# A change to a kernel

A Trainium2 kernel in raw Bass. Each change is traced through the code before it is run; then its result is given, and at the end why.

## The inputs

From the reference program:

~~~python
D_MODEL = 2048
BATCH = 1
SEQ = 256
DEPTH = 2
N_MIXERS = 2
N_HEADS = 16
HEAD_DIM = D_MODEL // N_HEADS
D_FF = 4 * D_MODEL
CONV_WIDTH = 3
Q_BLOCK = 128
N_ATTN_LAYERS = (DEPTH + 1) // 2
N_CONV_LAYERS = DEPTH // 2
N_MOD = 6
DEEPNORM_ALPHA = (2.0 * DEPTH) ** 0.25
DEEPNORM_BETA = (8.0 * DEPTH) ** -0.25
LN_EPS = 1e-5
MOD_INIT_SCALE = 0.1
kernel_name = "hybrid_stickbreak_shortconv_deepnorm_adaln"
_drawn_inputs = setup_inputs
def setup_inputs(seed: int = 0) -> dict:
    key = jax.random.key(seed)
    ks = jax.random.split(key, 20)
    d, f = D_MODEL, D_FF
    nrm = jax.random.normal
    x = nrm(ks[0], (BATCH, SEQ, d), jnp.float32)
    c = nrm(ks[1], (BATCH, d), jnp.float32)
    mod_w = nrm(ks[2], (DEPTH, d, N_MOD * d), jnp.float32) * (d ** -0.5) * MOD_INIT_SCALE
    mod_b = nrm(ks[3], (DEPTH, N_MOD * d), jnp.float32) * 0.01
    ln_g = 1.0 + 0.02 * nrm(ks[4], (DEPTH, 2, d), jnp.float32)
    ln_b = 0.02 * nrm(ks[5], (DEPTH, 2, d), jnp.float32)
    v_col_scale = jnp.concatenate([jnp.ones((2 * d,), jnp.float32),
                                   jnp.full((d,), DEEPNORM_BETA, jnp.float32)])
    attn_w_qkv = nrm(ks[6], (N_ATTN_LAYERS, d, 3 * d), jnp.float32) * (d ** -0.5) * v_col_scale
    attn_w_o = nrm(ks[7], (N_ATTN_LAYERS, d, d), jnp.float32) * (d ** -0.5) * DEEPNORM_BETA
    conv_w_in = nrm(ks[8], (N_CONV_LAYERS, d, 3 * d), jnp.float32) * (d ** -0.5)
    conv_w = nrm(ks[9], (N_CONV_LAYERS, CONV_WIDTH, d), jnp.float32) * (CONV_WIDTH ** -0.5)
    conv_b = nrm(ks[10], (N_CONV_LAYERS, d), jnp.float32) * 0.01
    conv_w_out = nrm(ks[11], (N_CONV_LAYERS, d, d), jnp.float32) * (d ** -0.5) * DEEPNORM_BETA
    mlp_w1 = nrm(ks[12], (DEPTH, d, f), jnp.float32) * (d ** -0.5) * DEEPNORM_BETA
    mlp_b1 = nrm(ks[13], (DEPTH, f), jnp.float32) * 0.01
    mlp_w2 = nrm(ks[14], (DEPTH, f, d), jnp.float32) * (f ** -0.5) * DEEPNORM_BETA
    mlp_b2 = nrm(ks[15], (DEPTH, d), jnp.float32) * 0.01
    return {"x": x, "c": c, "mod_w": mod_w, "mod_b": mod_b, "ln_g": ln_g, "ln_b": ln_b,
            "attn_w_qkv": attn_w_qkv, "attn_w_o": attn_w_o,
            "conv_w_in": conv_w_in, "conv_w": conv_w, "conv_b": conv_b, "conv_w_out": conv_w_out,
            "mlp_w1": mlp_w1, "mlp_b1": mlp_b1, "mlp_w2": mlp_w2, "mlp_b2": mlp_b2}
def setup_inputs(seed=0):
    import zlib
    import numpy as np
    out = dict(_drawn_inputs(seed))
    spreads = {}
    factors = {'mod_b': 5.646, 'conv_b': 8.0, 'mlp_b1': 8.0, 'mlp_b2': 5.372}
    for name, (base, spread) in spreads.items():
        noise = np.random.default_rng([zlib.crc32(name.encode()), seed]).standard_normal(out[name].shape)
        drawn = base * np.exp(spread * noise) if base else spread * noise
        out[name] = __import__('jax').numpy.asarray(drawn.astype(out[name].dtype))
    for name, factor in factors.items():
        out[name] = (out[name] * factor).astype(out[name].dtype)
    return out
~~~

## The kernel

This version passes the check below. Parts that the changes do not touch are left out, as marked.

~~~python
from contextlib import ExitStack
import numpy as np
import concourse.bass as bass
from concourse import mybir
F32 = mybir.dt.float32
F32R = mybir.dt.float32r
ALU = mybir.AluOpType
ACT = mybir.ActivationFunctionType
P = 128
CREDIT_RAW = 8
CREDIT_SPLIT = 4
CREDIT_BANKS = 2
# ... lines 13 to 15 left out
def build_trunk(nc, x, c, mod_w, mod_b, ln_g, ln_b, attn_w_qkv, attn_w_o,
                conv_w_in, conv_w, conv_b, conv_w_out, mlp_w1, mlp_b1, mlp_w2, mlp_b2, out):
    _, T, D = x.shape
    DEPTH = mod_w.shape[0]
    FF = mlp_w1.shape[2]
    KT = D // P
    TT = T // P
    HEADS = KT
    GC = 512
    GT = GC // P
    NCH = 8
# ... lines 27 to 29 left out
    SLOTS = 4
# ... lines 31 to 36 left out
    assert DEPTH == 2 and T == 2 * P and KT == 16 and conv_w.shape[1] == 3
    W_O = 3 * NG
    W_MLP = [W_O + NG, 0]
# ... lines 40 to 43 left out
    W_TAIL = [W_O, W_CIN - NG, W_COUT, W_END - NG]
# ... lines 45 to 53 left out
    LEADING = 6
    VISITS = ([(0, g, (0,)) for g in range(LEADING)] + [(0, g, (1,)) for g in range(LEADING)]
              + [(0, g, (0, 1)) for g in range(LEADING, QKV)]
# ... lines 57 to 59 left out
    N_VISITS = len(VISITS)
    QC = QKV * PART_CH
    BANK0 = N_VISITS - W_O
    def goes_on(v):
        return LEADING <= v < 2 * LEADING or QKV + LEADING <= v < N_VISITS
    MODT = UNITS * KT
    RING = 5
    WIDE = 2 * GC
# ... lines 68 to 87 left out
    def gates_split(b):
        return sum(is_gate(i) for i in range(b + 1))
    def reduced(b):
        return sum(not is_gate(i) for i in range(2, b + 1))
    def mods_written(b):
        return 2 * STARTS + sum(not is_gate(i) for i in range(STARTS, b + 1))
    def chained(i):
        if i < START_TILES:
            return i // PAIRS * PART_OPS + 2 * (i % PAIRS + 1)
        return 2 * PART_OPS + i - START_TILES + 1
    def tile_loaded(i):
        return 16 * sum(2 if s < START_TILES else 1 for s in range(i % RING, i + 1, RING))
    def block_chained(b):
        return PART_OPS * (b + 1) if b < 2 else chained(KT * b - 1)
    AHEAD = 4
    N_O, N_HEADS, N_MLP0 = W_O * NCH, W_O * NCH + SLOTS, W_MLP[0] * NCH
    FIRST_STEP = LEADING
    TILES_FIRST = START_TILES
# ... lines 106 to 111 stand in the diff
    TWO_TILES = (10, 13, 16, 18, 30, 36, 42, 48, 54, 60, 66, 71, 76, 81, 86, 90)
    NO_TILES = (19, 20, 21, 22, 23)
    def start_tile(n):
        return PAIRS + (n - 1) * PAIRS // (LEADING - 1)
    def tiles_early(n):
        if n < N_O:
            return 0 if n <= FIRST_STEP or n in NO_TILES else 2 if n in TWO_TILES else 1
        return int(n < N_HEADS + 20)
    TURN_BEHIND = {5: (0,), 6: (1,), 7: (2, 3)}
    H_HIGH_ORDER = [(0, 0), (0, 1), (0, 2), (1, 0), (1, 1), (0, 3), (1, 2), (1, 3)]
    H_LOW_ORDER = [(0, 0), (0, 1), (1, 0), (0, 2), (1, 1), (0, 3), (1, 2), (1, 3)]
    def h_highs(n, t, q):
        return n * TT * NG + H_HIGH_ORDER.index((t, q)) + 1
    def h_lows(n, t, q):
        return n * TT * NG + H_LOW_ORDER.index((t, q)) + 1
    TILES_OF = [tiles_early(n) for n in range(N_MLP0)]
    done = TILES_FIRST + N_HEAD_TILES + sum(TILES_OF)
    for n0, n1, unit in ((N_MLP0 + 8, W_TAIL[1] * NCH + 20, UNITS + SHIFT_F),
                         (W_CIN * NCH + 8, W_COUT * NCH + 20, UNITS + SCALE_F),
                         (W_MLP[1] * NCH + 12, W_MLP[1] * NCH + 160, UNITS + GATE_F)):
        first, last, free = done, block_of(unit) * KT, 0
        TILES_OF += [0] * (n0 - len(TILES_OF))
        while done < last:
            n, now = len(TILES_OF), 0
            wanted = first + (n - n0 + 1) * (last - first) / (n1 - n0)
            while n >= free and done + now < min(wanted, last) and now < 2:
                now += 1
                if (done + now) % KT == 0:
                    b = (done + now) // KT
# ... lines 141 to 143 left out
            done += now
# ... lines 145 to 156 left out
    ctx = ExitStack()
    with ctx:
        def sb(name, shape, dt=F32):
            return ctx.enter_context(nc.sbuf_tensor(name, shape, dt))
        def sem(name):
            return ctx.enter_context(nc.semaphore(name))
        with ExitStack() as early:
            q_t = early.enter_context(nc.sbuf_tensor("q_t", [P, KT, T], F32))
            k_t = early.enter_context(nc.sbuf_tensor("k_t", [P, KT, T], F32))
            v_tok = early.enter_context(nc.sbuf_tensor("v_tok", [P, TT, D], F32))
            early.enter_context(nc.sbuf_tensor("under_res", [P, TT, D], F32))
        with ExitStack() as early:
            early.enter_context(nc.sbuf_tensor("under_hid", [P, 2, KT, T], F32R))
            spare_high = early.enter_context(nc.sbuf_tensor("spare_high", [P, SPARES, CK, GC], F32R))
            spare_low = early.enter_context(nc.sbuf_tensor("spare_low", [P, SPARES, CK, GC], F32R))
        hid_high = sb("hid_high", [P, KT, T], F32R)
        hid_low = sb("hid_low", [P, KT, T], F32R)
        y = sb("y", [P, KT, T])
        res = sb("res", [P, TT, D])
        h_high = sb("h_high", [P, KT, T], F32R)
        h_low = sb("h_low", [P, KT, T], F32R)
        raw = sb("raw", [P, NCH, CK, GC])
        w_high = sb("w_high", [P, SLOTS, CK, GC], F32R)
        w_low = sb("w_low", [P, SLOTS, CK, GC], F32R)
        mod_raw = sb("mod_raw", [P, RING, WIDE])
# ... lines 182 to 187 stand in the diff
        soft = [sig_rows[:, i * ZC:(i + 1) * ZC] for i in range(2)]
        sp = [sig_rows[:, (2 + i) * ZC:(3 + i) * ZC] for i in range(3)]
        gate_high = sb("gate_high", [P, WIDE], F32R)
        with ExitStack() as before_heads:
            gate_low = before_heads.enter_context(nc.sbuf_tensor("gate_low", [P, WIDE], F32R))
        probs = sb("probs", [P, 3, ZC])
        vrow = sig_rows[:, 0:5 * P].rearrange("p (b n) -> p b n", b=5)
        vec = sb("vec", [P, V_ALL])
        mod = sb("mod", [P, DEPTH * MODT])
        cond = sb("cond", [P, 2, KT])
        coef = sb("coef", [P, LNS - 1, 3, KT])
        coef0 = sb("coef0", [P, KT])
# ... lines 200 to 206 stand in the diff
        roots = sb("roots", [P, TT, 3])
# ... lines 208 to 214 stand in the diff
        def turned_sums(b):
            return bank[4], bank[1 if b == HEADS_BLOCK else 7]
        c_ps = bank[5][:, 0:KT]
        def start_ps(v):
            return bank[2 * (v % 2)], bank[2 * (v % 2) + 1]
        def x_in_ps(k):
            return bank[5 + k % GT // 2][:, T * (k % 2):T * (k % 2 + 1)]
        def h0_pieces(b):
            if b == 0:
                return [(slice(k, k + 1), stage[:, 0, k:k + 1]) for k in range(GT // 2)]
            return [(start_tiles(b), stage[:, 0, GT // 2:GT] if b == 1 else stage[:, (b - 1) % 2])]
# ... lines 226 to 231 stand in the diff
        x_in = sem("x_in")
        gate_in = sem("gate_in")
        rows_in = sem("rows_in")
        y_in = sem("y_in")
        consts = sem("consts")
        raw_in = [sem(f"raw_in{j}") for j in range(NCH)]
        mod_in = [sem(f"mod_in{r}") for r in range(RING)]
        raw_used = sem("raw_used")
        high_done = sem("high_done")
        chunk_mult = sem("chunk_mult")
        banks_free = sem("banks_free")
        parts_out = sem("parts_out")
        post_done = sem("post_done")
        rows_done = sem("rows_done")
        half_mult = sem("half_mult")
        rows_turned = sem("rows_turned")
        pads = sem("pads")
        hidden_high = sem("hidden_high")
        squared = sem("squared")
        mod_chain = sem("mod_chain")
        gate_upper = sem("gate_upper")
        gate_split = sem("gate_split")
        mod_sums = sem("mod_sums")
        mod_reduced = sem("mod_reduced")
        mod_done = sem("mod_done")
        gate_done = sem("gate_done")
        turned = sem("turned")
        turned_out = sem("turned_out")
        cond_act = sem("cond_act")
        cond_dve = sem("cond_dve")
        coefs = sem("coefs")
        h_act = sem("h_act")
# ... lines 264 to 271 stand in the diff
        ln_tmp = sem("ln_tmp")
        ln_res = sem("ln_res")
        ln_stat = sem("ln_stat")
        ln_chain = sem("ln_chain")
        root_act = sem("root_act")
        xn_done = sem("xn_done")
        xn_turned = sem("xn_turned")
        x_free = sem("x_free")
        h_high_done = sem("h_high_done")
        h_done = sem("h_done")
        res_done = sem("res_done")
        pre_tmp = sem("pre_tmp")
        out_mean = sem("out_mean")
        out_done = sem("out_done")
        out_dma = sem("out_dma")
        qkv_rows = attn_w_qkv[0].rearrange("(k p) n -> p k n", p=P)
        wo_rows = attn_w_o[0].rearrange("(k p) n -> p k n", p=P)
        cin_rows = conv_w_in[0].rearrange("(k p) n -> p k n", p=P)
# ... lines 290 to 295 left out
        g_row, b_row = flat(q_t[:, KT // 2:KT, :]), flat(k_t[:, KT // 2:KT, :])
# ... lines 297 to 336 left out
        block = ctx.enter_context(nc.Block())
        @block.sync
        def _(sp_):
            mod_units = mod_rows[0].rearrange("p k (u n) -> p k u n", n=D)
            def weights(w):
                if w < W_MLP[0]:
                    return wo_rows, 0, (w - W_O) * GC
# ... lines 344 to 353 left out
            def load_chunk(n):
                if n < N_O:
# ... lines 356 to 365 left out
            def load_tiles(i0, i1):
                for i in range(i0, i1):
# ... lines 368 to 376 left out
                    elif b < QUARTERS:
# ... lines 378 to 388 left out
            for n in range(1, LEADING):
                load_tiles(start_tile(n), start_tile(n + 1))
                load_chunk(n)
            load_tiles(start_tile(LEADING), START_TILES)
# ... lines 393 to 395 left out
                    sp_.dma_start(res[:, :, GC:D], x_rows[:, :, GC:D]).then_inc(x_in, 16)
                m = n - 1 if n < QC - 1 else n - AHEAD
                if FIRST_STEP <= m and (n < QC - 1 or n >= QC - 2 + AHEAD):
                    load_tiles(TILE_AT[m], TILE_AT[m] + TILES_OF[m])
            heads0 = TILE_AT[N_HEADS] - N_HEAD_TILES
            for i in range(AHEAD):
                load_chunk(N_HEADS + AHEAD + i)
                load_tiles(heads0 + i * N_HEAD_TILES // AHEAD, heads0 + (i + 1) * N_HEAD_TILES // AHEAD)
            load_tiles(TILE_AT[N_HEADS], TILE_AT[N_HEADS + AHEAD])
            for n in range(N_HEADS + 2 * AHEAD, N_CHUNKS):
                load_chunk(n)
                load_tiles(TILE_AT[n - AHEAD], TILE_AT[n - AHEAD + 1])
            o_rows = out[0].rearrange("(t p) d -> p t d", p=P)
            for t in range(TT):
                for q in range(NG):
                    sp_.wait_ge(out_done, NG * t + q + 1)
                    sp_.dma_start(o_rows[:, t, cols(q)], res[:, t, cols(q)]).then_inc(out_dma, 16)
            sp_.wait_ge(out_dma, 16 * NG * TT)
# ... lines 414 to 438 stand in the diff
                ins.then_inc(coefs, 1)
                pool.wait_ge(coefs, n_coef[0])
            def coefficients(n):
                half = n % 2
                g = vec[:, V_LNG + n * KT:V_LNG + (n + 1) * KT]
                b = vec[:, V_LNB + n * KT:V_LNB + (n + 1) * KT]
                k = coef[:, n]
                nl = (n + 1) // 2
                sh = nl * MODT + (SHIFT_M if half else SHIFT_F) * KT
                sc = sh + KT
                step(pool.tensor_scalar(k[:, SC1], mod[:, sc:sc + KT], 1.0, 1.0, ALU.add, ALU.mult))
                step(pool.tensor_tensor(k[:, A_], k[:, SC1], g, ALU.mult))
                step(pool.tensor_tensor(k[:, B_], k[:, SC1], b, ALU.mult))
                step(pool.tensor_tensor(k[:, B_], k[:, B_], mod[:, sh:sh + KT], ALU.add))
            need = [SCALE_F, UNITS + SCALE_M, UNITS + SCALE_F]
            for n in range(LNS - 1):
                pool.wait_ge(mod_done, mods_written(block_of(need[n])))
                coefficients(n)
# ... lines 457 to 461 left out
        def _(act):
# ... lines 463 to 477 left out
            act.nop().then_inc(banks_free, CREDIT_BANKS)
            act.wait_ge(c_turned, 1)
            act.activation(cond[:, 0, :], c_ps, ACT.Exp, scale=-1.0).then_inc(cond_act, 1)
            act.wait_ge(turned, 5)
            act.activation(vec[:, 0:V_CW], bank[7][:, 0:V_CW], ACT.Copy).then_inc(turned_out, 1)
            act.activation(vec[:, V_CW:V_ALL], bank[6][:, 0:V_ALL - V_CW], ACT.Copy).then_inc(turned_out, 1)
# ... lines 484 to 493 left out
            def load_later(n, g):
                if g == 1:
                    load_gate(n + 1)
                elif n % 2 == 0 and g > 1:
                    load_y(n // 2, g - 2)
            def high(n):
                if n in GATE_AT:
                    b = GATE_AT[n]
                    act.wait_ge(mod_chain, block_chained(b))
                    if gates_split(b) > 1:
                        act.wait_ge(mod_sums, previous_gate(b) + 1)
                    act.activation(gate_high[:, :], mod_acc[:, b % 2, :], ACT.Copy).then_inc(gate_upper, 1)
                act.wait_ge(raw_in[n % NCH], n // NCH * 16 + 16)
                act.wait_ge(chunk_mult, free_after(n) + 1 + CREDIT_SPLIT)
                act.activation(chunk_slots(n)[0], raw[:, n % NCH], ACT.Copy).then_inc(high_done, 1)
            def highs(w, late=None, first=SLOTS):
                for j in range(first, NCH):
                    high(w * NCH + j)
                    if late and j == SLOTS:
                        late()
                for j in range(SLOTS):
                    high((w + 1) * NCH + j)
                act.wait_ge(chunk_mult, w * NCH + (CREDIT_SPLIT + NCH))
            def soft_log(s):
                e = soft[s % 2]
                act.wait_ge(att_z, s + 1)
                if s >= 2:
                    act.wait_ge(att_sp, s - 1)
                act.activation(e, z_ps[s % 4][:, 0:ZC], ACT.Abs).then_inc(att_act, 1)
                act.wait_ge(att_act, 2 * s + 1)
                act.activation(e, e, ACT.Exp, scale=-1.0).then_inc(att_act, 1)
                act.wait_ge(att_act, 2 * s + 2)
                act.activation(e, e, ACT.Ln, bias=1.0).then_inc(att_l, 1)
            def visit_banks(v):
                r, g, _ = VISITS[v]
                if g >= QK:
                    rows = v_tok[:, :, cols(g - QK)]
                    return [(start_ps(v)[t][:, :], rows[:, t, :]) for t in range(TT)]
                rows = flat((q_t, k_t)[g // NG][:, g % NG * GT:(g % NG + 1) * GT, :])
                return [(start_ps(v)[b][:, :], rows[:, b * 2 * T:(b + 1) * 2 * T]) for b in range(2)]
            def take_out(v):
                act.wait_ge(chunk_mult, LAST_CHUNK[v] + 1 + CREDIT_SPLIT)
                r, g, _ = VISITS[v]
                for src, dst in visit_banks(v):
                    ins = act.activation(dst, src, ACT.Copy,
                                         scale=ZSCALE if r == QUARTERS - 1 and g < NG else 1.0)
                ins.then_inc(parts_out if goes_on(v + 2) else banks_free, 1)
            def put_back(v):
                act.wait_ge(parts_out, sum(goes_on(u) for u in range(2, v + 1)))
                for dst, src in visit_banks(v):
                    ins = act.activation(dst, src, ACT.Copy)
                ins.then_inc(banks_free, 1)
            def make_h0(b):
                act.wait_ge(cond_dve, b + 4)
                act.wait_ge(turned, 5 + max(b, 1))
                for ks, rows in h0_pieces(b):
                    for t in range(ks.start, ks.stop):
                        act.activation(rows[:, t - ks.start, :], x_in_ps(t), ACT.Identity,
                                       scale=coef0[:, t:t + 1], bias=mod[:, t:t + 1]).then_inc(h_act, 1)
                    act.wait_ge(h_act, ks.stop)
                    act.activation(h_high[:, ks, :], rows, ACT.Copy).then_inc(h0_high, 1)
            visit_at = {n + SLOTS: v for v, n in LAST_CHUNK.items()}
# ... lines 556 to 566 stand in the diff
                    if goes_on(v + 2):
                        put_back(v + 2)
                if n == LEADING + 2:
                    make_h0(1)
                high(n)
                if n % QC == QC - 1 and n // QC + 1 < QUARTERS:
                    make_h0(n // QC + 2)
                if n == QC:
                    load_gate(0)
            def empty(par, dst):
                act.activation(dst(0), bank[2 * par][:, :], ACT.Copy)
                act.activation(dst(1), bank[2 * par + 1][:, :], ACT.Copy).then_inc(banks_free, 1)
            def copy_rows(par, dst):
                act.activation(dst[:, 0, :], bank[2 * par][:, :], ACT.Copy)
                act.activation(dst[:, 1, :], bank[2 * par + 1][:, :], ACT.Copy).then_inc(rows_done, 1)
# ... lines 582 to 595 stand in the diff
                output_high(o)
            def make_h(n, t, q):
                i = (n * TT + t) * NG + q
                act.wait_ge(xn_turned, i + 1)
                if t:
                    act.wait_ge(h_done, h_lows(n, 0, q))
                elif n:
                    act.wait_ge(h_done, h_lows(n - 1, 1, q))
                for m in range(GT):
                    k = q * GT + m
                    ins = act.activation(turned_h(q)[:, m, :], x_ps[i % NG][:, m * P:(m + 1) * P], ACT.Identity,
                                         scale=coef[:, n, A_, k:k + 1], bias=coef[:, n, B_, k:k + 1])
                ins.then_inc(x_free, 1)
            def make_h_high(n, t, q):
                act.wait_ge(x_free, (n * TT + t) * NG + q + 1)
                act.activation(h_high[:, q * GT:(q + 1) * GT, toks(t)], turned_h(q), ACT.Copy).then_inc(h_high_done, 1)
            def make_both(n, t, q):
                make_h(n, t, q)
                make_h_high(n, t, q)
            def root(n, t):
# ... lines 616 to 620 left out
                act.activation(r, r, ACT.Exp, scale=-0.5).then_inc(root_act, 1)
# ... lines 622 to 659 left out
            def turned_hidden(layer, f, g):
# ... lines 661 to 664 left out
                for m in range(GT):
                    at = f * KT + g * GT + b1 + m
                    ins = act.activation(feat[:, m, :], bank[2 * (g % 2) + m // 2][:, T * (m % 2):T * (m % 2 + 1)],
                                         ACT.Relu, bias=vec[:, at:at + 1])
                ins.then_inc(banks_free, 1)
                act.wait_ge(banks_free, w + BANK0 + CREDIT_BANKS + 1)
# ... lines 671 to 704 left out
        def _(dve):
# ... lines 706 to 714 left out
            def add_tiles(i0, i1):
                for i in range(i0, i1):
# ... lines 717 to 719 left out
                    if b == 0:
                        part, pair = divmod(i, PAIRS)
                        sums = [mod_acc[:, part, 0:GC], mod_acc[:, part, GC:WIDE]]
                        for a in range(2):
                            k = 2 * pair + a
                            if pair == 0:
                                dve.tensor_scalar(sums[a], rows[:, a * GC:(a + 1) * GC], cond[:, 1, k:k + 1], None,
                                                  ALU.mult).then_inc(mod_chain, 1)
                            else:
                                dve.wait_ge(mod_chain, chained(i - 1) - 1 + a)
                                dve.scalar_tensor_tensor(out=sums[a], in0=rows[:, a * GC:(a + 1) * GC],
                                                         scalar=cond[:, 1, k:k + 1], in1=sums[a],
                                                         op0=ALU.mult, op1=ALU.add).then_inc(mod_chain, 1)
                        if pair == PAIRS - 1:
                            dve.wait_ge(mod_chain, chained(i))
                            dve.tensor_tensor(sums[0], sums[0], sums[1], ALU.add).then_inc(mod_chain, 1)
# ... lines 736 to 743 left out
            def write_block(b):
                dve.wait_ge(mod_sums, b + 1)
                if not is_gate(b) and b > 1:
                    for i, ps in enumerate(turned_sums(b)):
                        dve.tensor_reduce(sums[:, i * GT:(i + 1) * GT], ps[:, :].rearrange("p (m n) -> p m n", m=GT),
                                          mybir.AxisListType.X, ALU.add).then_inc(mod_reduced, 1)
                    dve.wait_ge(mod_reduced, 2 * reduced(b))
                if b < STARTS:
# ... lines 752 to 754 left out
                    for part, unit in ((0, SHIFT_M), (1, SCALE_M)):
                        t = unit * KT + ks.start
                        dve.tensor_tensor(mod[:, t:t + n], (sums if b > 1 else mod_ps)[:, n * part:n * (part + 1)],
# ... lines 758 to 770 left out
                dve.tensor_tensor(mod[:, t:t + WT], sums[:, 0:WT], vec[:, V_MODB + t:V_MODB + t + WT],
# ... lines 772 to 782 left out
            def step(n):
                low(n)
                if n in GATE_AT:
                    b = GATE_AT[n]
                    dve.wait_ge(gate_upper, gates_split(b))
                    dve.tensor_tensor(gate_low[:, :], mod_acc[:, b % 2, :], gate_high[:, :].bitcast(F32), ALU.subtract
                                      ).then_inc(gate_split, 1)
                if n in WRITE_AFTER:
                    write_block(WRITE_AFTER[n])
                add_tiles(TILE_AT[n], TILE_AT[n] + TILES_OF[n])
                if n % QC == QC - 1 and n // QC + 1 < QUARTERS:
                    low_h0(n // QC + 2)
            def steps(w, between=None, late=None, late_at=SLOTS, each=None, first=SLOTS):
                for j in range(first, SLOTS + NCH):
                    if between and j == NCH:
                        between()
                    step(w * NCH + j)
                    if late and j == late_at:
                        late()
                    if each:
                        each(j - SLOTS)
            add_tiles(0, PAIRS)
            write_block(0)
            low(0)
            low_h0(0)
            for n in range(1, LEADING):
                add_tiles(start_tile(n), start_tile(n + 1))
                low(n)
            add_tiles(start_tile(LEADING), START_TILES)
            step(LEADING)
# ... lines 813 to 832 stand in the diff
                    softplus(s)
                if s == HEADS_WRITE:
                    write_block(HEADS_BLOCK)
                add_tiles(head_tile, head_tile + HEAD_TILES.get(s, 0))
                head_tile += HEAD_TILES.get(s, 0)
                o = s - 4
                if o < 0:
                    continue
                dve.wait_ge(att_hi, o + 1)
                dve.tensor_tensor(h_low[:, o, :], o_ps[o % 2], h_high[:, o, :].bitcast(F32),
                                  ALU.subtract).then_inc(att_lo, 1)
            def take(n, g, t):
                w = W_TAIL[n] + g
                if g == NG - 1 and t == 0:
                    dve.wait_ge(half_mult, n + 1)
                else:
                    dve.wait_ge(chunk_mult, w * NCH + CREDIT_SPLIT + NCH)
                dve.wait_ge(gate_done, 2 * HALVES * (n + 1))
                ins = dve.scalar_tensor_tensor(out=scaled[:, t, :], in0=gate_row[:, cols(g)], scalar=1.0,
                                               in1=bank[2 * (g % 2) + t][:, :], op0=ALU.add, op1=ALU.mult)
# ... lines 853 to 855 left out
                else:
                    ins.then_inc(banks_free, 1)
                    dve.wait_ge(banks_free, BANK0 + CREDIT_BANKS + w + 1)
# ... lines 859 to 908 left out
            def tail(n, before=None):
# ... lines 910 to 913 left out
                for j in range(SLOTS, NCH):
                    step(last + j)
# ... lines 916 to 922 left out
                step(after)
# ... lines 924 to 926 left out
                step(after + 1)
                step(after + 2)
# ... lines 929 to 935 left out
                step(after + 3)
# ... lines 937 to 939 left out
                step(after + 4)
                low_h(n, 0, 3)
                low_h(n, 1, 2)
                step(after + 5)
                step(after + 6)
                low_h(n, 1, 3)
                step(after + 7)
# ... lines 947 to 971 left out
            def down_group(layer, f, g):
# ... lines 973 to 976 left out
                for t in range(TT):
                    yt = y_tok[:, t, cols(g)]
                    ins = dve.tensor_tensor(yt, yt, bank[2 * (g % 2) + t][:, :], ALU.add)
                ins.then_inc(banks_free, 1)
# ... lines 981 to 989 left out
            def turned_conv(i):
# ... lines 991 to 993 left out
                dve.wait_ge(banks_free, w + BANK0 + CREDIT_BANKS + 1)
# ... lines 995 to 1007 left out
                dve.tensor_tensor(gated[:, :, 2:T + 2], feat, y[:, g * GT:(g + 1) * GT, :], ALU.mult
                                  ).then_inc(conv_step, 1)
                steps_ = 1 + 2 * GT
                for tap in (2, 1, 0):
                    for m in range(GT):
# ... lines 1013 to 1015 left out
                        src = gated[:, m, tap:tap + T]
# ... lines 1017 to 1047 left out
        def _(pe):
            pe.nop().then_inc(chunk_mult, CREDIT_SPLIT)
            pe.wait_ge(consts, 5)
# ... lines 1051 to 1055 left out
            for b, n in enumerate(rows):
                dst = bank[7 if b < 3 else 6]
                pe.transpose(dst[:, at[b]:at[b] + n], vrow[0:n, b, :], ident[0:n, 0:n]).then_inc(turned, 1)
# ... lines 1059 to 1070 left out
            def feature_row(dsts, k, wh, wl, first, last):
                for m in range(GT):
                    c = slice(m * P, (m + 1) * P)
                    dst = dsts[m // 2][:, T * (m % 2):T * (m % 2 + 1)]
                    pe.matmul(dst, wh[:, c], h_high[:, k, :], start=first and m % 2 == 0, stop=False,
                              skip_group_check=True)
                    pe.matmul(dst, wh[:, c], h_low[:, k, :], start=False, stop=False, skip_group_check=True)
                    ins = pe.matmul(dst, wl[:, c], h_high[:, k, :], start=False, stop=last,
                                    skip_group_check=True)
                return ins
            def token_row(par, t, k, wh, wl, high, low, first, last):
                dst, c = bank[2 * par + t][:, :], slice(t * P, (t + 1) * P)
                pe.matmul(dst, high[:, k, c], wh, start=first, stop=False, skip_group_check=True)
                pe.matmul(dst, high[:, k, c], wl, start=False, stop=False, skip_group_check=True)
                return pe.matmul(dst, low[:, k, c], wh, start=False, stop=last, skip_group_check=True)
            def turn(u, par, rows):
                pe.wait_ge(rows_done, u + 1)
                for m in range(GT):
                    for t in range(TT):
                        at = T * (m % 2) + P * t
                        ins = pe.transpose(bank[2 * par + m // 2][:, at:at + P], rows[:, t, m * P:(m + 1) * P],
                                           ident[:])
                ins.then_inc(rows_turned, 1)
            def sum_mod(b):
                acc = mod_acc[:, b % 2, :]
                if is_gate(b):
                    pe.wait_ge(gate_split, gates_split(b))
                else:
                    pe.wait_ge(mod_chain, block_chained(b))
                if is_gate(b):
                    for i in range(2):
                        pe.matmul(gate_ps[i][:, :], ones[:], gate_high[:, cols(i)], start=True, stop=False)
                        ins = pe.matmul(gate_ps[i][:, :], ones[:], gate_low[:, cols(i)], start=False, stop=True)
                elif b > 1:
                    for t in range(WT):
                        dst = turned_sums(b)[t // GT][:, t % GT * P:(t % GT + 1) * P]
                        ins = pe.transpose(dst, acc[:, t * P:(t + 1) * P], ident[:])
                else:
                    for t in range(WT // 2):
                        ins = pe.matmul(mod_ps[:, t:t + 1], acc[:, t * P:(t + 1) * P], ones[:, 0:1].bitcast(F32),
                                        start=True, stop=True)
                ins.then_inc(mod_sums, 1)
# ... lines 1113 to 1131 stand in the diff
                if jj == jjs[0]:
                    pe.wait_ge(banks_free, v + 1)
                pe.wait_ge(raw_used, CREDIT_RAW + n + 1)
                wh, wl = w_high[:, n % SLOTS], w_low[:, n % SLOTS]
                for kk in range(CK):
                    k = CK * jj + kk
                    pe.wait_ge(h0_done, k + 1 if r == 0 and jj == 0 else H0_PIECES[r + 1])
                    begins, ends = r == 0 and k == 0, k == GT - 1
                    if g < QK:
                        ins = feature_row(start_ps(v), r * GT + k, wh[:, kk, :], wl[:, kk, :], begins, ends)
                    else:
                        for t in range(TT):
                            ins = token_row(v % 2, t, r * GT + k, wh[:, kk, :], wl[:, kk, :], h_high, h_low,
                                            begins, ends)
                ins.then_inc(chunk_mult, 1)
                if n == LEADING - 2:
                    sum_mod(1)
# ... lines 1149 to 1158 stand in the diff
                for kk in range(CK):
                    for t in tiles:
                        k = CK * j + kk
                        ins = token_row(par, t, k, wh[:, kk, :], wl[:, kk, :], high, low, k == 0, k == KT - 1)
                return ins
            def group(w, par, high, low, ready=None, hook=None, hook_at=TURN_AFTER):
                pe.wait_ge(banks_free, w + BANK0 + 1)
                for j in range(NCH):
                    if ready:
                        ready(j)
                    chunk(w, par, j, range(TT), high, low).then_inc(chunk_mult, 1)
                    if hook and j == hook_at:
                        hook()
                    sum_after(w * NCH + j)
            def last_group(n, par, high, low, ready=None):
                w = W_TAIL[n] + NG - 1
                pe.wait_ge(banks_free, w + BANK0 + 1)
                alone = 0 if w == END else NCH - HELD
# ... lines 1177 to 1194 left out
                    if i >= NG:
                        pe.wait_ge(x_free, i - NG + 1)
                    for m in range(GT):
                        at = (q * GT + m) * P
                        ins = pe.transpose(x_ps[i % NG][:, m * P:(m + 1) * P], res[:, t, at:at + P], ident[:])
                    ins.then_inc(xn_turned, 1)
            def first_group(n):
                w = W_TAIL[n] + NG
                pe.wait_ge(banks_free, w + BANK0 + 1)
                for t in range(TT):
                    for j in range(SLOTS):
                        pe.wait_ge(h_done, h_lows(n, t, j * CK // GT))
                        ins = chunk(w, 0, j, (t,), h_high, h_low)
                        if t:
                            ins.then_inc(chunk_mult, 1)
                        elif j == SLOTS - 2:
                            turn_xn(n, 1, range(NG))
                for j in range(SLOTS, NCH):
# ... lines 1213 to 1244 stand in the diff
            def o_ready(j):
                pe.wait_ge(att_lo, CK * (j + 1))
            def o_ready_first(j):
                if j in (1, 2):
                    heads(STEPS - 3 + j)
                o_ready(j)
            def tail(n, high, low, ready, first_ready, before=None):
                w0 = W_TAIL[n]
                for g in range(NG - 1):
                    group(w0 + g, g % 2, high, low, ready if g else first_ready, None if g else before)
                last_group(n, (NG - 1) % 2, high, low, ready)
                if n < LNS - 1:
                    first_group(n)
            def mlp(layer):
                w0, s0, u0 = W_MLP[layer], S_MLP[layer], U_MLP[layer]
                for f in range(FC):
                    wf, sf, uf = w0 + f * (2 * NG), s0 + f * NG, u0 + f * NG
                    for g in range(NG):
# ... lines 1263 to 1297 left out
~~~

## The check

Each version is built for the chip and then run in the instruction-level simulator with its race detector on. The run must end, and the outputs must be finite and agree with the reference within bounds. A version can fail by a data race, a semaphore race, a deadlock, NaN or inf, wrong values, a read of memory that it has not written, or a refusal by the build. The simulator fills memory that was never written with NaN and refuses most reads of bytes that still belong to an earlier tile. The race detector takes semaphore waits and drains, with what follows from them, as order. Queue order serves between TensorE's matmuls and transposes, except in the row-tile case below; on another engine it does not order a compute instruction's write after an earlier compute instruction's read, whatever the distance. It also counts as data races, when nothing orders them, two engines on one PSUM bank and 32-partition quadrant, reads included; two matmuls from different row tiles of one tiling mode into one bank and quadrant; and two Pool instructions in which different Q7 cores both read or both write the same 16 partitions, the cores being counted from each operand's start partition. A wait on an engine's compute instruction covers its earlier compute instructions. Most reads of SBUF or PSUM bytes last written under another tensor's name are refused, padding included.

## Change 1, to the kernel above

~~~diff
--- before.py
+++ after.py
@@ -106,6 +106,9 @@
     X_LOAD, X_TURN = 9, 14
     HEAD_TILES = {s: 1 for s in range(3, 16)} | {16: 2, 17: 2, 18: 2, 19: 1}
     N_HEAD_TILES = sum(HEAD_TILES.values())
+    SCORES_AT = {N_O - 10: 0, N_O - 7: 1, N_O - 2: 2}
+    SOFT_AT = {N_O - 5: 0, N_O - 1: 1, N_O + SLOTS - 1: 2}
+    SOFTPLUS_AT = {N_O - 3: 0, N_O: 1, N_O + SLOTS - 1: 2}
     HEADS_BLOCK, HEADS_SUM, HEADS_WRITE = 8, 12, 14
     SUMS_AFTER = {18: 2, 38: 3, 52: 4, 69: 5, 82: 6, 92: 7, N_HEADS + 3: 9, N_HEADS + 20: 10}
     WRITE_AFTER = {20: 2, 42: 3, 56: 4, 73: 5, 86: 6, 96: 7, N_HEADS + 7: 9, N_HEADS + 26: 10}
@@ -182,6 +185,8 @@
         mod_acc = sb("mod_acc", [P, 2, WIDE])
         gate_row = sb("gate_row", [P, D])
         stage = sb("stage", [P, 2, GT, T])
+        with ExitStack() as before_tails:
+            masked = before_tails.enter_context(nc.sbuf_tensor("masked", [P, P], F32R))
         gated = sb("gated", [P, GT, T + 2])
         ZC = T + P
         sig_rows = stage[:, :, :, :].rearrange("p a g t -> p (a g t)")
@@ -200,7 +205,7 @@
         ident = sb("ident", [P, P])
         ones = sb("ones", [P, P], F32R)
         neg_ones = sb("neg_ones", [P, P])
-        neg_tri = sb("neg_tri", [P, P])
+        neg_tri = sb("neg_tri", [P, P], F32R)
         stats = sb("stats", [P, TT, NG, 6])
         sums = sb("sums", [P, WT])
         moments = sb("moments", [P, TT, 2])
@@ -208,7 +213,7 @@
         SC1, A_, B_ = range(3)
         bank = [ctx.enter_context(nc.psum_tensor(f"bank{i}", [P, 512], F32)) for i in range(8)]
         mod_ps = bank[4]
-        z_ps = [bank[5], bank[0], bank[6], bank[7]]
+        z_ps = [bank[5], bank[6], bank[7], bank[0]]
         o_ps = [bank[2][:, 0:T], bank[3][:, 0:T]]
         x_ps = [bank[5], bank[6], bank[7], bank[4]]
         gate_ps = [bank[4], bank[7]]
@@ -226,6 +231,7 @@
         H0_PIECES = [sum(len(h0_pieces(i)) for i in range(b + 1)) for b in range(STARTS)]
         LEAD = 3
         STEPS = HEADS + 3
+        MASK = 2.0 ** 100
         c_in = sem("c_in")
         c_turned = sem("c_turned")
         small_in = sem("small_in")
@@ -264,8 +270,8 @@
         h0_high = sem("h0_high")
         h0_done = sem("h0_done")
         att_z, att_act, att_l = sem("att_z"), sem("att_act"), sem("att_l")
-        att_sp, att_spm, att_cum = sem("att_sp"), sem("att_spm"), sem("att_cum")
-        att_a, att_am, att_o = sem("att_a"), sem("att_am"), sem("att_o")
+        att_sp, att_cum = sem("att_sp"), sem("att_cum")
+        att_a, att_o = sem("att_a"), sem("att_o")
         att_hi, att_lo = sem("att_hi"), sem("att_lo")
         conv_step = sem("conv_step")
         conv_c = sem("conv_c")
@@ -414,25 +420,18 @@
         @block.gpsimd
         def _(pool):
             pool.memset(ident[:], 0.0).then_inc(consts, 1)
-            pool.memset(neg_tri[:], -1.0).then_inc(consts, 1)
+            pool.memset(neg_tri[:].bitcast(F32), -1.0).then_inc(consts, 1)
             pool.memset(neg_ones[:], -1.0).then_inc(consts, 1)
             pool.memset(ones[:].bitcast(F32), 1.0).then_inc(consts, 1)
             pool.wait_ge(consts, 4)
             pool.affine_select(out=ident[:], in_=ident[:], compare_op=ALU.not_equal, fill=1.0, base=0,
                                pattern=[[-1, P]], channel_multiplier=1).then_inc(consts, 1)
-            pool.affine_select(out=neg_tri[:], in_=neg_tri[:], compare_op=ALU.is_ge, fill=0.0, base=0,
+            pool.affine_select(out=neg_tri[:], in_=neg_tri[:].bitcast(F32), compare_op=ALU.is_ge, fill=0.0, base=0,
                                pattern=[[-1, P]], channel_multiplier=1).then_inc(consts, 1)
-            def causal(t, done):
-                v = t.rearrange("p (b q) -> p b q", b=3)[:, 0:3:2, :]
-                pool.affine_select(out=v, in_=v, compare_op=ALU.is_gt, fill=0.0, base=0,
-                                   pattern=[[0, 2], [1, P]], channel_multiplier=-1).then_inc(done, 1)
-            for s in range(HEADS + 2):
-                if s < HEADS:
-                    pool.wait_ge(att_sp, s + 1)
-                    causal(sp[s % 3], att_spm)
-                if s >= 2:
-                    pool.wait_ge(att_a, s - 1)
-                    causal(probs[:, (s - 2) % 3, :], att_am)
+            pool.memset(masked[:].bitcast(F32), 0.0).then_inc(consts, 1)
+            pool.wait_ge(consts, 7)
+            pool.affine_select(out=masked[:], in_=masked[:].bitcast(F32), compare_op=ALU.not_equal, fill=MASK, base=0,
+                               pattern=[[-1, P]], channel_multiplier=1).then_inc(consts, 1)
             n_coef = [0]
             def step(ins):
                 n_coef[0] += 1
@@ -556,11 +555,8 @@
             high(0)
             make_h0(0)
             for n in range(1, N_O + SLOTS):
-                if n == N_O:
-                    soft_log(0)
-                elif n == N_O + SLOTS - 1:
-                    for s in range(1, LEAD):
-                        soft_log(s)
+                if n in SOFT_AT:
+                    soft_log(SOFT_AT[n])
                 if n in visit_at:
                     v = visit_at[n]
                     take_out(v)
@@ -582,14 +578,16 @@
             def output_high(o):
                 act.wait_ge(att_o, o + 1)
                 act.activation(h_high[:, o, :], o_ps[o % 2], ACT.Copy).then_inc(att_hi, 1)
-            for s in range(2, HEADS + 2):
-                if LEAD <= s < HEADS:
-                    soft_log(s)
-                a = s - 2
+            def attend(a):
                 act.wait_ge(att_cum, a + 1)
                 if a >= 3:
                     act.wait_ge(att_o, a - 2)
                 act.activation(probs[:, a % 3, :], z_ps[a % 4][:, 0:ZC], ACT.Exp).then_inc(att_a, 1)
+            attend(0)
+            for s in range(LEAD, HEADS + 2):
+                if s < HEADS:
+                    soft_log(s)
+                attend(s - 2)
                 if s >= 4:
                     output_high(s - 4)
             for o in range(HEADS - 2, HEADS):
@@ -813,20 +811,16 @@
             write_block(1)
             step(LEADING + 1)
             low_h0(1)
-            for n in range(LEADING + 2, N_O + 1):
-                step(n)
             def softplus(s):
                 dve.wait_ge(att_l, s + 1)
                 if s >= 3:
                     dve.wait_ge(att_cum, s - 2)
                 dve.scalar_tensor_tensor(out=sp[s % 3], in0=z_ps[s % 4][:, 0:ZC], scalar=0.0,
                                          in1=soft[s % 2], op0=ALU.max, op1=ALU.add).then_inc(att_sp, 1)
-            softplus(0)
-            for n in range(N_O + 1, N_O + SLOTS - 1):
+            for n in range(LEADING + 2, N_O + SLOTS):
                 step(n)
-            for s in range(1, LEAD):
-                softplus(s)
-            step(N_O + SLOTS - 1)
+                if n in SOFTPLUS_AT:
+                    softplus(SOFTPLUS_AT[n])
             head_tile = TILE_AT[N_HEADS] - N_HEAD_TILES
             for s in range(LEAD, STEPS + 1):
                 if s < HEADS:
@@ -1113,19 +1107,36 @@
             def sum_after(n):
                 if n in SUMS_AFTER:
                     sum_mod(SUMS_AFTER[n])
-            pe.wait_ge(consts, 6)
+            pe.wait_ge(consts, 8)
             def scores(s):
                 z = z_ps[s % 4]
                 if s >= 4:
                     pe.wait_ge(att_a, s - 3)
                 pe.matmul(z[:, 0:T], k_t[:, s, 0:P], q_t[:, s, :], start=True, stop=False,
                           skip_group_check=True)
-                pe.matmul(z[:, T:ZC], k_t[:, s, P:T], q_t[:, s, P:T], start=False, stop=True,
+                pe.matmul(z[:, T:ZC], k_t[:, s, P:T], q_t[:, s, P:T], start=False, stop=False,
+                          skip_group_check=True)
+                pe.matmul(z[:, 0:ZC].rearrange("p (b q) -> p b q", b=3)[:, 0:3:2, :], masked[:],
+                          neg_tri[:].unsqueeze(1).broadcast_to([P, 2, P]), start=False, stop=True,
                           skip_group_check=True).then_inc(att_z, 1)
-            def lead_scores():
-                pe.wait_ge(banks_free, BANK0 + CREDIT_BANKS + W_O - 1)
-                for s in range(1, LEAD):
-                    scores(s)
+            def sums(a):
+                z, m = z_ps[a % 4], sp[a % 3]
+                pe.wait_ge(att_sp, a + 1)
+                pe.matmul(z[:, 0:T], neg_tri[:].bitcast(F32), m[:, 0:T], start=False, stop=False, skip_group_check=True)
+                pe.matmul(z[:, P:T], neg_ones[:], m[:, T:ZC], start=False, stop=False, skip_group_check=True)
+                pe.matmul(z[:, T:ZC], neg_tri[:].bitcast(F32), m[:, T:ZC], start=False, stop=True,
+                          skip_group_check=True).then_inc(att_cum, 1)
+            def output(o):
+                dst = o_ps[o % 2]
+                if o == 0:
+                    pe.wait_ge(banks_free, BANK0 + CREDIT_BANKS + W_O)
+                pe.wait_ge(att_a, o + 1)
+                if o >= 2:
+                    pe.wait_ge(att_lo, o - 1)
+                pe.matmul(dst, v_tok[:, 0, o * P:(o + 1) * P], probs[:, o % 3, 0:T],
+                          start=True, stop=False, skip_group_check=True)
+                pe.matmul(dst[:, P:T], v_tok[:, 1, o * P:(o + 1) * P], probs[:, o % 3, T:ZC],
+                          start=False, stop=True, skip_group_check=True).then_inc(att_o, 1)
             sum_mod(0)
             for n, (v, jj) in enumerate(CHUNKS):
                 r, g, jjs = VISITS[v]
@@ -1149,10 +1160,12 @@
                 sum_after(n)
                 if n % QC == X_TURN and n // QC + 1 < QUARTERS:
                     turn_x(n // QC + 1)
-                if n == N_O - 5:
-                    scores(0)
-                elif n == N_O - 2:
-                    lead_scores()
+                if n in SCORES_AT:
+                    if SCORES_AT[n] == LEAD - 1:
+                        pe.wait_ge(mod_reduced, 2 * reduced(HEADS_BLOCK - 1))
+                    scores(SCORES_AT[n])
+            sums(0)
+            pe.wait_ge(banks_free, BANK0 + CREDIT_BANKS + W_O - 1)
             def chunk(w, par, j, tiles, high, low):
                 pe.wait_ge(raw_used, w * NCH + CREDIT_RAW + j + 1)
                 wh, wl = chunk_slots(w * NCH + j)
@@ -1213,32 +1226,13 @@
                     pe.wait_ge(h_done, h_lows(n, 1, j * CK // GT))
                     chunk(w, 0, j, range(TT), h_high, h_low).then_inc(chunk_mult, 1)
                     sum_after(w * NCH + j)
-            def sums(a):
-                z, m = z_ps[a % 4], sp[a % 3]
-                pe.wait_ge(att_spm, a + 1)
-                pe.matmul(z[:, 0:T], neg_tri[:], m[:, 0:T], start=False, stop=False, skip_group_check=True)
-                pe.matmul(z[:, P:T], neg_ones[:], m[:, T:ZC], start=False, stop=False, skip_group_check=True)
-                pe.matmul(z[:, T:ZC], neg_tri[:], m[:, T:ZC], start=False, stop=True,
-                          skip_group_check=True).then_inc(att_cum, 1)
-            def output(o):
-                dst = o_ps[o % 2]
-                if o == 0:
-                    pe.wait_ge(banks_free, BANK0 + CREDIT_BANKS + W_O)
-                pe.wait_ge(att_am, o + 1)
-                if o >= 2:
-                    pe.wait_ge(att_lo, o - 1)
-                pe.matmul(dst, v_tok[:, 0, o * P:(o + 1) * P], probs[:, o % 3, 0:T],
-                          start=True, stop=False, skip_group_check=True)
-                pe.matmul(dst[:, P:T], v_tok[:, 1, o * P:(o + 1) * P], probs[:, o % 3, T:ZC],
-                          start=False, stop=True, skip_group_check=True).then_inc(att_o, 1)
             def heads(s):
-                if LEAD <= s < HEADS:
+                if s < HEADS:
                     scores(s)
-                if 2 <= s < HEADS + 2:
+                if s < HEADS + 2:
                     sums(s - 2)
-                if s >= 3:
-                    output(s - 3)
-            for s in range(2, STEPS - 2):
+                output(s - 3)
+            for s in range(LEAD, STEPS - 2):
                 heads(s)
                 if s == HEADS_SUM:
                     sum_mod(HEADS_BLOCK)
~~~

### Trace

1. The hunks, in order.
- Constants: `SCORES_AT`, `SOFT_AT`, `SOFTPLUS_AT`, schedules around `N_O`.
- SBUF: `masked` [P,P] F32R, allocated and released just before `gated`, so it shares `gated`'s bytes. `neg_tri` becomes F32R.
- PSUM: `z_ps` goes from banks 5,0,6,7 to banks 5,6,7,0.
- `MASK` = 2^100. Semaphores `att_spm` and `att_am` are removed.
- - Pool: `neg_tri` memset, and read by its `affine_select`, through bitcasts; `masked` made with `consts` 7 and 8; the `causal` loop removed.
- ACT: `soft_log` by table; `attend` split out, `attend(0)` first.
- DVE: `softplus` by table.
- PE: `consts` 8; a third matmul in `scores`; `sums` waits `att_sp`; `output` waits `att_a`; lead scores by table with a `mod_reduced` wait; `sums(0)` and a `banks_free` wait after the chunk loop; `heads` from s = 3.

2. Is the mask right? `neg_tri` keeps -1 where partition p >= column q, else 0. `masked` is 2^100 times identity. The product gives -2^100 where key p >= query q. The removed `causal` kept q - p > 0, so the same set is masked. The view `[:, 0:3:2, :]` names blocks 0 and 2 of ZC = 384, the two diagonal blocks. For masked elements Abs gives 2^100, Exp(-2^100) gives 0, Ln(1) gives 0, and max(z,0) gives 0, so `sp` is 0. The final Exp gives 0. No inf arises.

3. PSUM bits in `scores`. The first matmul has start=True and clears the bank's bits. The second overwrites T:ZC, and the third adds on columns already written. That agrees with the PSUM page of the Trainium skill. Moving size is 256 columns, within one bank.

4. F32R operands. `affine_select` writes both F32R tensors, and `sums` reads `neg_tri` through a F32 bitcast beside F32 `sp`. Both matmul operands have matching types in each call. Pool touches only SBUF.

5. `consts`: four memsets, two selects, one memset make 7. The Pool wait for 7 precedes the last select, which makes 8, and PE waits 8 before any `scores`. This adds up.

6. Lead scores. With NG = 4, N_O = 96, and QC = 24, assuming the usual group order in the unprinted part of `VISITS`. Scores(0) follows n = 86 (visit 49), which waited `banks_free` 50, so visits 0..47 were taken out; groups 0 and 4 of the last quarter are visits 42 and 46. Banks 5 and 6 were last read by `make_h0(4)`, covered by PE's `h0_done` wait for r = 3.

7. Bank 7 for scores(2) at n = 94. Block 7 is transposed there after n = 92 and reduced in DVE step 96. PE now waits `mod_reduced` for it. Can this deadlock? Step 96 needs high(96), which needs chunk 92 if `free_after` is four back. ACT passes n = 95 with `att_z` >= 2, met after n = 89. DVE's softplus(0) after step 93 needs ACT's n = 91. softplus(1) stands after write_block(7). No cycle. `is_gate` is unprinted; blocks 5 and 6 fit as the gate.

8. Tail of the lead. ACT's soft_log(2) at n = 99 needs scores(2) and `att_sp` 1. PE's `sums(0)` needs only softplus(0). `banks_free` 55 needs take_out(52), done at ACT n = 97. `attend(0)` then finds `att_cum` 1. The order runs through.

9. `masked` against `gated`. PE's last read is scores(15). The conv writes come later. The pads write is in lines left out; nothing is concluded from it.

10. Removed Pool waits. `sp[s%3]` is rewritten after `att_cum` s-2 and `probs` after `att_o` a-2. PE reads after `att_sp` and `att_a` directly. These close.

11. Bank 0 is now `z_ps[3]`, used by heads 3, 7, 11 and 15. At the start, scores(3) comes after `banks_free` 55, so visit 52 has left bank 0. At the end, STEPS = 19 and the loop is s = 3..16: heads(15) issues scores(15) into bank 0, and heads(16) issues sums(14) and output(13). sums(15) waits for heads(17), called from `o_ready_first` with j = 1.

12. What does PE issue between? `tail` for n = 0 calls `group(w0 + 0, 0, ...)`. At j = 0 it runs `o_ready(0)` (`att_lo` >= 2), then `chunk(w, 0, 0, ...)`, whose `token_row` writes `bank[2 * par + t]` with par = 0: banks 0 and 1. Its k = 0 matmul has start=True, so head 15's scores are overwritten before sums(15). Before the change 15 % 4 = 3 meant bank 7; bank 0 held head 13, whose Exp was covered by output(13)'s wait in heads(16).

13. Are the earlier readers of bank 0 ordered? output(13) waits for `att_a` 14, issued after soft_log(15), and `att_lo` 12, issued by DVE after softplus(15). So chunk 0's write comes after those two reads; only the values are destroyed.

14. The next reader is not ordered. At j = 1 PE runs heads(17): sums(15) adds into bank 0 and raises `att_cum` to 16; output(14) waits only `att_a` 15. Then `o_ready(1)` waits `att_lo` 4, and chunk 1 writes bank 0 again for k = 2 and 3. ACT's `attend(15)` waits only `att_cum` 16 and reads `z_ps[3][:, 0:ZC]`, bank 0. The wait for `att_a` 16 comes in output(15), at j = 2, after chunk 1. `raw_used` and `banks_free` 55 do not involve that Exp. TensorE writes and a ScalarE read meet in one bank and all quadrants with no order.

15. Weighing: the mask, the lead schedule and the counts hold. The bank permutation puts head 15 in the first output projection group's bank. Values would be wrong as well, but that is seen only at the output comparison; the unordered PE write against ACT's Exp read is met during the run on every schedule. The call of `tail` is unprinted, yet `o_ready_first` holds the last two `heads` calls, which fixes this order. The forecast is a data race on bank 0.

Verdict before the run: it fails with a data race (chance of passing: 4 in 100).

### Result

The version failed with a data race.

~~~text
PsumBankConflict: PSUM bank conflict (core 0): Activation READ(bank0) and the earlier PE WRITE(bank0) both use PSUM bank 0, partitions 0-31, and nothing orders them: the earlier instruction is PE instruction #2161 and engine Activation is only synchronized with PE instructions through #2150.
Prior Instruction I-12450 :  PE Matmult out=[dt.float32@bank0_set:[[512, 128], [1, 512]]] in=[dt.float32r@w_high_set+1536:[[4096, 128], [1, 512]], dt.float32r@h_low_set+768:[[4096, 128], [1, 128]]] start_tensor_calc=False stop_tensor_calc=False tile_size=(128, 128) tile_position=(0, 0) 
Current Instruction I-3260 : ACT Activation wait:S[att_o]>=13 out=[dt.float32@probs_set:[[1152, 128], [1, 384]]] in=[dt.float32@bank0_set:[[512, 128], [1, 384]], 0, 1, 0] func=ActivationFunctionType.Exp  update:S[att_a]++1
~~~

## Trying a fix

Step 14 found this: PE #2161, `h_low_set+768` (k = 3), belongs to chunk 1 and writes bank 0; ACT's Exp with `att_o` >= 13 is `attend(15)`, ordered only through PE #2150. Issuing `heads(17)` and `heads(18)` before chunk 0 also cures step 12's overwrite.

~~~diff
--- before.py
+++ after.py
@@ -1233,5 +1233,5 @@
                     sums(s - 2)
                 output(s - 3)
-            for s in range(LEAD, STEPS - 2):
+            for s in range(LEAD, STEPS):
                 heads(s)
                 if s == HEADS_SUM:
@@ -1240,6 +1240,4 @@
                 pe.wait_ge(att_lo, CK * (j + 1))
             def o_ready_first(j):
-                if j in (1, 2):
-                    heads(STEPS - 3 + j)
                 o_ready(j)
             def tail(n, high, low, ready, first_ready, before=None):
~~~

`output(15)` now waits `att_a` 16 before chunk 0, so head 15's sums and Exp are finished with bank 0. Its waits depend on earlier heads and already prepared data, and the printed head loops of ACT and DVE need neither chunk 0 nor chunk 1, so no deadlock is expected. The remaining risk is later: the pads of `gated`, which share bytes with `masked`, are written in lines left out. Passing is likely. Chance of passing: 86 in 100.

The patched version passed the check.

The run confirms that finishing all heads before the first group leaves no fault that the check sees; the patched version was not run on a chip. The patch cures the fault and keeps change 1, except that in its line `for s in range(LEAD, STEPS - 2):` the bound becomes `STEPS`. It gives up the interleaving of chunks 0 to 2 with `heads(17)` and `heads(18)`, which the kernel had before. Another mend, not tried here, would put head 15 in `bank[5]`, behind a wait for `att_a` 13; the next writes of that bank rest partly on left-out lines.

## Why change 1 failed

The Trainium skill's PSUM page makes two engines on one bank and quadrant at once a collision, reads included; that rule and the message decide the case. A chip would be harmed: besides the collision, the code destroys head 15's scores.

Before the change head 15 had bank 7, which the first group's chunk matmuls do not write, and head 13's Exp in bank 0 was covered by the wait of `output(13)`.

The trace in hindsight. Steps 11 to 14 decided it: head 15 in bank 0, chunk 0 over its scores, and chunk 1 unordered with `attend(15)`.

Step 14 is false twice. "output(14) waits only `att_a` 15": it also waits `att_lo` 13. "ACT's `attend(15)` waits only `att_cum` 16": it also waits `att_o` 13. Neither extra wait orders chunk 1 against the Exp.

Step 7 rested on left-out lines, `free_after` and `is_gate`; step 6 on the unprinted part of `VISITS`; step 9 left the pads write open, and the calls of `turned_conv` are not printed. The patched version keeps the mask, `masked` and the lead schedule and passes, which settles those doubts for the simulator. The wrong values named in step 15 were never compared, since the run stopped at the race; the patched version does not have that overwrite.

To carry over. When a rotation of PSUM banks is permuted, work out which bank the last few items land in, and check that each one's final read is ordered before the next phase's first write to that bank.
